# A change to a kernel

A Trainium2 kernel in raw Bass for eight cores. Each change is traced through the code before it is run; then its result is given, and at the end why.

## The inputs

From the reference program:

~~~python
D_MODEL = 2048
BATCH = 16
SEQ = 256
DEPTH = 1
DEC_BATCH = 8
DEC_SEQ = 1024
PAST_LEN = 512
GRID_W = 64
N_HEADS = 16
N_KV_HEADS = 4
HEAD_DIM = 128
ROPE_THETA = 10000.0
Q_BLOCK = 128
N_RET_HEADS = 8
RET_KEY_DIM = 128
RET_VAL_DIM = 256
RET_CHUNK = 128
D_FF = ((8 * D_MODEL // 3 + 255) // 256) * 256
EPS = 1e-6
ATTN_Q = N_HEADS * HEAD_DIM
ATTN_KV = N_KV_HEADS * HEAD_DIM
RET_QK = N_RET_HEADS * RET_KEY_DIM
RET_V = N_RET_HEADS * RET_VAL_DIM
IN_SPLITS = (ATTN_Q, ATTN_KV, ATTN_KV, RET_QK, RET_QK, RET_V, RET_V, D_MODEL, D_MODEL)
IN_OFFSETS = tuple(sum(IN_SPLITS[:i + 1]) for i in range(len(IN_SPLITS) - 1))
N_IN = sum(IN_SPLITS)
kernel_name = 'hybrid_gqa_retention_prefix_dit_step'
def setup_inputs(seed: int = 0) -> dict:
    key = jax.random.key(seed)
    ks = jax.random.split(key, 32)
    f32 = jnp.float32
    def nrm(k, shape, scale):
        return jax.random.normal(k, shape, f32) * scale
    base_decay = jnp.log(2.0 ** (5.0 + jnp.arange(N_RET_HEADS, dtype=f32)) - 1.0)
    return {
        'x_prompt': nrm(ks[0], (BATCH, SEQ, D_MODEL), 1.0),
        'x_sample': nrm(ks[1], (DEC_BATCH, DEC_SEQ, D_MODEL), 1.0),
        'cache_attn_k': nrm(ks[2], (DEC_BATCH, DEPTH, PAST_LEN, N_KV_HEADS, HEAD_DIM), 1.0),
        'cache_attn_v': nrm(ks[3], (DEC_BATCH, DEPTH, PAST_LEN, N_KV_HEADS, HEAD_DIM), 1.0),
        'state_ret_fwd': nrm(ks[4], (DEC_BATCH, DEPTH, N_RET_HEADS, RET_KEY_DIM, RET_VAL_DIM), 0.5),
        'state_ret_bwd': nrm(ks[5], (DEC_BATCH, DEPTH, N_RET_HEADS, RET_KEY_DIM, RET_VAL_DIM), 0.5),
        'c': nrm(ks[6], (DEC_BATCH, D_MODEL), 1.0),
        'c_ctx': nrm(ks[7], (D_MODEL,), 1.0),
        'norm_attn': 1.0 + nrm(ks[8], (DEPTH, D_MODEL), 0.01),
        'norm_ffn': 1.0 + nrm(ks[9], (DEPTH, D_MODEL), 0.01),
        'w_mod': nrm(ks[10], (DEPTH, D_MODEL, 6 * D_MODEL), 0.5 * D_MODEL ** -0.5),
        'b_mod': nrm(ks[11], (DEPTH, 6 * D_MODEL), 0.01),
        'w_in': nrm(ks[12], (DEPTH, D_MODEL, N_IN), D_MODEL ** -0.5),
        'q_norm': 1.0 + nrm(ks[13], (DEPTH, HEAD_DIM), 0.01),
        'k_norm': 1.0 + nrm(ks[14], (DEPTH, HEAD_DIM), 0.01),
        'ret_decay_fwd': base_decay[None, :] + nrm(ks[15], (DEPTH, N_RET_HEADS), 0.01),
        'ret_decay_bwd': base_decay[None, :] + nrm(ks[16], (DEPTH, N_RET_HEADS), 0.01),
        'ret_norm': 1.0 + nrm(ks[17], (DEPTH, RET_V), 0.01),
        'w_branch_attn': nrm(ks[18], (DEPTH, ATTN_Q, D_MODEL), ATTN_Q ** -0.5),
        'w_branch_ret': nrm(ks[19], (DEPTH, RET_V, D_MODEL), RET_V ** -0.5),
        'w_out': nrm(ks[20], (DEPTH, D_MODEL, D_MODEL), D_MODEL ** -0.5),
        'w_ffn_gate': nrm(ks[21], (DEPTH, D_MODEL, D_FF), D_MODEL ** -0.5),
        'w_ffn_up': nrm(ks[22], (DEPTH, D_MODEL, D_FF), D_MODEL ** -0.5),
        'w_ffn_down': nrm(ks[23], (DEPTH, D_FF, D_MODEL), D_FF ** -0.5),
        'final_norm': 1.0 + nrm(ks[24], (D_MODEL,), 0.01),
    }
~~~

## The kernel

This version passes the check below. Parts that the changes do not touch are left out, as marked.

~~~python
import math
from contextlib import ExitStack
import numpy as np
import concourse.bass as bass
import concourse.mybir as mybir
from concourse.bass_utils import run_bass_kernel_spmd
F32 = mybir.dt.float32
BF16 = mybir.dt.bfloat16
I32 = mybir.dt.int32
AF = mybir.ActivationFunctionType
ALU = mybir.AluOpType
AX = mybir.AxisListType
D = 2048
DFF = 5632
EPS = 1e-6
NTOK = 1536
NT = 12
# ... lines 18 to 20 left out
TB_DF, TB_MF, TB_DB, TB_MB, TB_I2, TB_XF, TB_XB, NTB = 0, 128, 256, 384, 512, 640, 768, 896
# ... lines 22 to 27 left out
    "w_in": _w_in_tiles(),
# ... lines 29 to 35 left out
def win_idx(c0):
    if c0 < 3072:
        return 2 * (c0 // 512)
    return 12 + (c0 - 3072) // 256
# ... lines 40 to 56 left out
class Buf:
    __slots__ = ("last_w", "readers", "excl", "by_eng")
    def __init__(self, excl=False):
        self.last_w = None
        self.readers = []
        self.excl = excl
        self.by_eng = {}
# ... lines 64 to 82 left out
class Kern:
# ... lines 84 to 132 left out
    def inherit(self, new, old):
        last = {}
        dmas = []
        for b in old:
            for o in ([b.last_w] if b.last_w is not None else []) + b.readers:
                if o.is_dma:
                    if o not in dmas:
                        dmas.append(o)
                elif o.eng not in last or last[o.eng].idx < o.idx:
                    last[o.eng] = o
        rs = list(last.values()) + dmas
        for b in new:
            b.readers = b.readers + rs
# ... lines 146 to 199 left out
def build():
    nc = bass.Bass("TRN2", target_bir_lowering=False)
    def din(name, shape):
        return nc.dram_tensor(name, list(shape), F32, kind="ExternalInput").ap()
    def dout(name, shape):
        return nc.dram_tensor(name, list(shape), F32, kind="ExternalOutput").ap()
# ... lines 206 to 212 left out
    rtab_d = din("rtab", [128, NTB])
# ... lines 214 to 221 left out
    def wt(nm, idx):
        (_, nk, _, nc_) = TILES[nm][idx]
        o = woffs[nm][idx]
        return wflat[nm][o:o + 128 * nk * nc_].rearrange("(p e) -> p e", p=128)
# ... lines 226 to 231 left out
    ors_d = nc.dram_tensor("ors", [16, 128, NTOK], BF16, kind="Internal").ap()
    grow_d = nc.dram_tensor("grow", [4, D], F32, kind="Internal").ap()
    x1s_d = nc.dram_tensor("x1s", [NTOK, D], F32, kind="Internal").ap()
    with ExitStack() as st0:
        K = Kern(nc, st0)
# ... lines 237 to 261 left out
        def ACT(out, in_, func, reads, writes, scale=1.0, bias=0.0, accum_out=None):
            if accum_out is None:
                K.op("act", lambda: nc.scalar.activation(out=out, in_=in_, func=func, bias=bias, scale=scale), reads, writes)
            else:
                K.op("act", lambda: nc.scalar.activation(out=out, in_=in_, func=func, bias=bias, scale=scale, accum_out=accum_out), reads, writes)
# ... lines 267 to 279 left out
        def RSUM(out, in_, reads, writes):
            K.op("dve", lambda: nc.vector.reduce_sum(out, in_, axis=AX.X), reads, writes)
# ... lines 282 to 285 left out
        def DMA(queue, out, in_, dsem, reads, writes, is_out=False):
            eng = nc.sync if queue == "sp" else nc.gpsimd
            K.dma(queue, lambda: eng.dma_start(out=out, in_=in_), dsem, reads, writes, is_out=is_out)
# ... lines 289 to 306 left out
        lg = sbt("lg", [128, 16], F32)
# ... lines 308 to 311 left out
        ssq = sbt("ssq", [128, 2, 8], F32)
# ... lines 313 to 317 left out
        st4 = sbt("st4", [128, 4, 4], F32)
        nw4 = sbt("nw4", [128, 16], F32)
        HT = (perm[0] + 31) // 32 * 32
        hT = at("hT", HT, [128, 3, 16, 512], BF16)
        WS = HT + 48 * KB
        R = WS + 32 * KB
        ident = ctab[:, CT_ID:CT_ID + 128]
        pbk = [st0.enter_context(nc.psum_tensor(f"pbk{i}", [128, 512], F32)) for i in range(8)]
        pbb = [Buf(excl=True) for _ in range(8)]
# ... lines 327 to 334 stand in the diff
        wrot = [0]
        def wload(parts, s=None):
            if s is None:
                s = wrot[0] % 4
                wrot[0] += 1
            for src, off in parts:
                ne = src.shape[1]
                DMA("pool", wsl[s][:, off:off + ne], src, wsem[s], [], [wbuf[s]])
            return wsl[s], wbuf[s]
        def wview(slot, off, nk, ncol):
            return slot[:, off:off + nk * ncol].rearrange("p (k n) -> p k n", k=nk)
# ... lines 346 to 353 left out
        mb = Buf()
        mb2 = Buf()
        hTb = [[Buf() for _ in range(16)] for _ in range(NT)]
        oasb = [[Buf() for _ in range(3)] for _ in range(16)]
        orsb = [Buf() for _ in range(8)]
        def htile(t, k):
            return hT[:, t // 4, k, (t % 4) * 128:(t % 4 + 1) * 128]
        DMA("sp", ctab[:], ctab_d[:, :], csem, [], [cb])
        DMA("sp", pcol[:], pcols_d[:, :], csem, [], [cb])
        DMA("sp", qkb[:], qkn_d.rearrange("(a d) -> a d", a=2).partition_broadcast(128), csem, [], [cb])
# ... lines 364 to 373 left out
        modq = [c + 8 * i for c in range(8) for i in range(2)] + list(range(16, 48))
        def mod_step(bank, s=None):
            cblk = modq.pop(0)
            slot, wb = wload([(wt("w_mod", cblk), 0)], s)
            wv = wview(slot, 0, 16, 256)
            ab, abb = bank
            mp = ab[:, 0:4].rearrange("p (c w) -> p c w", w=2)
            for j in range(2):
                for k in range(16):
                    MM(mp[:, j, :], wv[:, k, j * 128:(j + 1) * 128], sct[:, k, :], k == 0, k == 15, [wb, mb], [abb])
            tgt = mb if cblk < 16 else mb2
            bm = pcol[:, PC_BMOD + 2 * cblk:PC_BMOD + 2 * cblk + 2].unsqueeze(2).to_broadcast([128, 2, 2])
            TT(modt[:, 2 * cblk:2 * cblk + 2, :], mp, bm, ALU.add, [abb, cb], [tgt])
        def col(t3, j, w):
            return t3[:, j, w:w + 1]
        def acc(bk, bkb, ncols, lhs_fn, rhs_fn, nk, reads_fn, k0=0, ktot=None):
            kt = nk if ktot is None else ktot
# ... lines 391 to 397 stand in the diff
        def xs_of(t):
            return t % 4 if t < 8 else 4 + t % 2
        def xn_of(t):
            return t % 2 if t < 8 else 2 + t % 2
        def x_load(t, after=()):
            s = xs_of(t)
            DMA("sp", xsl[s][:], x_d[t * 128:(t + 1) * 128, :], xsem[s], list(after), [xb[s]])
# ... lines 405 to 410 left out
        def x_trans(t):
            q = xn_of(t)
            for k8 in range(2):
                tb_, tbb = pbk[6 + k8], pbb[6 + k8]
# ... lines 415 to 425 left out
        def modulate(c):
            for w in range(2):
                STT(gsa[:, 2 * c:2 * c + 2, w], modt[:, 16 + 2 * c:18 + 2 * c, w], 1.0, pcol[:, PC_NA + 2 * c:PC_NA + 2 * c + 2],
                    ALU.add, ALU.mult, [mb, cb], [mb])
            for k in (2 * c, 2 * c + 1):
                hs, hbs = hT[:, 0:2, k, :], [hTb[t][k] for t in range(8)]
                if k % 2 == 0:
                    ACT(hs, hs, AF.Identity, hbs + [mb], hbs, scale=col(gsa, k, 0), bias=col(modt, k, 0))
                else:
                    TS(hs, hs, col(gsa, k, 0), col(modt, k, 0), ALU.mult, ALU.add, hbs + [mb], hbs)
# ... lines 436 to 442 left out
        def start_slot():
            n = srot[0]
            srot[0] += 1
            return (4, 5, 6, 0, 1)[n % 5] if n < 10 else (4, 5, 6)[n % 3]
# ... lines 447 to 449 left out
        for t in range(8):
            if t + 1 < 8:
                x_norm(t + 1)
            if t + 4 < 8:
                x_load(t + 4)
            x_trans(t)
# ... lines 456 to 473 stand in the diff
        qTb = [[[Buf() for _ in range(NT)] for _ in range(4)] for _ in range(2)]
        pTb = [Buf() for _ in range(NPT)]
        utb, t2b, qbb, osbb, oSb = ([Buf() for _ in range(n)] for n in (4, 2, 4, 2, 2))
        ssqb, rcpb = [Buf(), Buf()], [Buf(), Buf()]
        oSsem = [K.dsem(f"oS{i}") for i in range(2)]
        tabsem = K.dsem("tab")
        cksem, cvsem = K.dsem("ck"), [K.dsem(f"cv{i}") for i in range(4)]
# ... lines 481 to 487 stand in the diff
            MEMSET(vall[:, kt, :, 128:129], 1.0, [vb[kt]])
        def build_tab(dst, dstb, i):
            nb = qkb[:, i, :].unsqueeze(1).to_broadcast([128, 8, 128])
            TT(dst[:, 0, :, :], qtab[:, 0, :, :], nb, ALU.mult, [qtabb, cb], [dstb])
            for hh in range(2):
                for qq in range(2):
                    o_ = hh * 64 + qq * 32
                    s_ = hh * 64 + (1 - qq) * 32
                    TT(dst[:, 1, :, o_:o_ + 32], qtab[:, 1, :, o_:o_ + 32],
                       qkb[:, i, s_:s_ + 32].unsqueeze(1).to_broadcast([128, 8, 32]), ALU.mult, [qtabb, cb], [dstb])
        build_tab(ktab, ktabb, 1)
        build_tab(qtab, qtabb, 0)
        KO = 6
        def kproj_mm(t, bk, bkb, k0, nk):
# ... lines 502 to 511 stand in the diff
                    x_load(t, [hTb[0][2 * c]])
            for t in range(KO):
                kproj_mm(t, pbk[t], pbb[t], 2 * c, 2)
# ... lines 515 to 517 left out
        def pool_bank(lst, hold=False):
            while lst[brot[0] % len(lst)] in held:
# ... lines 520 to 524 left out
            return pbk[i], pbb[i]
        def release(bk):
            held.difference_update([i for i in range(8) if pbk[i] is bk])
        def z_front(bk, bkb, t, tab, tabb, ni):
            i = zc[0]
# ... lines 530 to 536 stand in the diff
                tt_, ttb = t2[i % 2], t2b[i % 2]
                TT(u3, z3, tab[:, 0, t, :].unsqueeze(1).to_broadcast([128, 4, 128]), ALU.mult, [bkb, tabb], [ub])
                zv = bk[:].rearrange("p (g h q d) -> p g h q d", g=4, h=2, q=2)[:, :, :, ::-1, :]
                ov = tt_[:].rearrange("p (g h q d) -> p g h q d", g=4, h=2, q=2)
                tv = tab[:, 1, t, :].rearrange("p (h q d) -> p h q d", h=2, q=2)
                for hh in range(2):
                    TT(ov[:, :, hh, :, :], zv[:, :, hh, :, :], tv[:, hh, :, :].unsqueeze(1).to_broadcast([128, 4, 2, 32]), ALU.mult,
                       [bkb, tabb], [ttb])
# ... lines 545 to 551 stand in the diff
            return i
        def z_scale(i, t, kout):
            p2 = (i // 2) % 2
            rv = rst[:, p2, (i % 2) * 4:(i % 2) * 4 + 4].unsqueeze(2).to_broadcast([128, 4, 128])
            u3 = ut[i % 4][:].rearrange("p (g d) -> p g d", g=4)
            TT(qb[i % 4][:].rearrange("p (g d) -> p g d", g=4), u3, rv, ALU.mult, [utb[i % 4], ssqb[p2]], [qbb[i % 4]])
            if kout and t >= 8:
                TT(u3, u3, rv, ALU.mult, [utb[i % 4], ssqb[p2]], [utb[i % 4]])
                DMA("sp", nk_d[(t - 8) * 128:(t - 7) * 128, :], ut[i % 4][:], utsem[i % 4], [utb[i % 4]], [], is_out=True)
        def z_trans(i, t, bank, dstT, dstTb):
            tb_, tbb = bank
# ... lines 563 to 609 left out
        ALLB = [0, 1, 2, 3, 4, 5, 6, 7]
        brot[0] = 6
        kg = proj_gen(kpair, range(8), ktab, ktabb, 1, kT, kTb, ALLB, pre=KO, step=16)
        def v_tile(t):
            bk, bkb = pool_bank(ALLB)
            acc(bk, bkb, 512, lambda k: htile(t, k), lambda k: vpair[k // 8][0][:, k % 8, :], 16,
                lambda k: [hTb[t][k], vpair[k // 8][1]])
            src = bk[:].rearrange("p (g d) -> p g d", g=4)
            if t % 2 == 0 or t >= 8:
                CPA(vall[:, t, :, 0:128], src, [bkb], [vb[t]])
            else:
                CPV(vall[:, t, :, 0:128], src, [bkb], [vb[t]])
            if t >= 8:
# ... lines 623 to 629 stand in the diff
        for t in range(8):
            for _ in range(3):
                if not kdone and next(kg, "done") == "done":
# ... lines 633 to 655 left out
        for c in range(4):
            DMA("pool", vall[:, 12 + c, :, 0:128], cv_d[c * 128:(c + 1) * 128, :].rearrange("p (g d) -> p g d", g=4), cvsem[c], [], [vb[12 + c]])
        K.inherit([ckb], [wbuf[5]])
        DMA("pool", cksl[:], ck_d.rearrange("(c p) n -> p c n", p=128), cksem, [], [ckb])
# ... lines 660 to 668 left out
        def ck_trans(c):
            tb_, tbb = pool_bank(ALLB)
# ... lines 671 to 681 left out
        uc = [0]
        pti = [0]
        def attn_gen(g):
# ... lines 685 to 711 left out
            def quad_items(hl, blk, kts, slots):
# ... lines 713 to 733 left out
                def out():
                    tb_, tbb = pool_bank([5, 6, 7])
                    tpv = tb_[:].bitcast(BF16)
                    for i in range(4):
                        TRP(tpv[:, i * 128:(i + 1) * 128], ob_[:, i, :], identb[:], [obb_, cb], [tbb])
                    CPA(oS[un % 2][:], tpv[:, 0:512], [tbb], [oSb[un % 2]])
                    DMA("sp", oas_d[4 * g + hl, :, blk * 512:(blk + 1) * 512], oS[un % 2][:], oSsem[un % 2], [oSb[un % 2]], [oasb[4 * g + hl][blk]])
# ... lines 741 to 744 left out
            def pop(n):
                while pvq and n > 0:
                    kind, f = pvq.pop(0)
                    if kind == "mm":
                        f()
                        n -= 1
                        nmm[0] -= 1
                    elif kind == "nrm":
                        f()
                    else:
                        delayed.append([3, f])
                while pvq and pvq[0][0] != "mm":
                    kind, f = pvq.pop(0)
                    if kind == "nrm":
                        f()
                    else:
                        delayed.append([3, f])
# ... lines 762 to 794 left out
        def weave(main, main_total, fill, fill_total):
            want, got, alive = 0.0, 0.0, True
            for w in main:
                want += w / main_total * fill_total
                while alive and got < want:
                    c = next(fill, None)
                    if c is None:
                        alive = False
                    else:
                        got += c
# ... lines 805 to 829 stand in the diff
        vrb = [[Buf() for _ in range(NT)] for _ in range(2)]
        XFb, XBb, DCb = ([Buf() for _ in range(8)] for _ in range(3))
        kzfb, kzbb, rtabb, tmb = Buf(), Buf(), Buf(), Buf()
        Sfbb, Sbbb = [Buf() for _ in range(NT)], [Buf() for _ in range(NT)]
        S32b = [Buf() for _ in range(6)]
        scsb = [Buf() for _ in range(3)]
        ontb = [Buf() for _ in range(2)]
        orSb = [Buf() for _ in range(2)]
        stb = [Buf(), Buf()]
        ssem = [K.dsem(f"st{i}") for i in range(6)]
        orsem = [K.dsem("orS0"), K.dsem("orS1")]
        rtsem = K.dsem("rtab")
        def v_gen(h, s, zbanks, step):
            pp = h % 2
            slot2, wb2 = wload([(wt("w_in", win_idx(5120 + 256 * h)), 0)], s)
            wv = wview(slot2, 0, 16, 256)
            for t in range(NT):
                bk, bkb = pool_bank(zbanks, True)
                for k0 in range(0, 16, step):
                    acc(bk, bkb, 256, lambda k: htile(t, k), lambda k: wv[:, k, :], step, lambda k: [hTb[t][k], wb2], k0=k0, ktot=16)
                    if k0 + step < 16:
                        yield 0.109 * step
                release(bk)
                if t % 2 == 0:
                    CPA(vr[pp][:, t, :], bk[:, 0:256], [bkb], [vrb[pp][t]])
# ... lines 855 to 862 stand in the diff
                if len(modq):
                    mod_step(pool_bank([5, 6, 7]), 4)
                    yield 0.8
        for g in range(4):
            if g < 3:
                fill = proj_gen(qpairs[g + 1], range(NT), qtab, qtabb, 0, qT[(g + 1) % 2], qTb[(g + 1) % 2], [5, 6, 7],
                                mods=(0, 1, 3, 5, 6, 8, 10), step=4)
                ft = 12 * 3.46 + 6 * 0.45 + 7 * 0.8
            else:
                fill = v01()
                ft = 2 * 20.9 + 1.6
# ... lines 874 to 892 stand in the diff
        def rt8(o):
            return rtab[:, o:o + 128].unsqueeze(1).to_broadcast([128, 8, 128])
        def build_dc():
            TT(DC[:], DC[:], rt8(TB_MF), ALU.mult, DCb + [rtabb], DCb)
# ... lines 897 to 909 stand in the diff
            for w in range(2):
                STT(gsf[:, :, w], modt[:, 64:80, w], 1.0, pcol[:, PC_NF:PC_NF + 16], ALU.add, ALU.mult, [mb2, cb], [mb2])
                for gi, c0 in ((0, 32), (1, 80)):
                    TS(gst3[:, 2 * w + gi, :], modt[:, c0:c0 + 16, w], 0.5 if gi == 0 else 1.0, None, ALU.mult, None, [mb2], [gstb])
            bk, bkb = pbank()
            TRP(bk[0:64, 0:128], gst[:], ident, [gstb, cb], [bkb])
            CPV(gTt[:], bk[0:64, 0:128], [bkb], [gstb])
            DMA("sp", grow_d.rearrange("g (k p) -> (g k) p", p=128), gTt[:], grsem, [gstb], [growb])
        def pbank():
            return pool_bank([0, 1, 5])
# ... lines 920 to 924 left out
        def rproj_gen(h):
            pp = h % 2
# ... lines 927 to 930 left out
            for nb in range(3):
# ... lines 932 to 938 left out
                acc(bk, bkb, 512, lambda k: wqk[:, k, 0:128], lambda k: hT[:, nb, k, :], 16, hr)
                z3 = bk[:].rearrange("p (c t) -> p c t", c=4)
                CPA(qrT[pp][:, blk], bk[:], [bkb], [qrb[pp][nb]])
                TT(qf[pp][:, blk].rearrange("p (c t) -> p c t", c=4), z3, xf, ALU.mult, [bkb, XFb[h]], [qfb[pp][nb]])
                TT(qbw[pp][:, blk].rearrange("p (c t) -> p c t", c=4), z3, xbk, ALU.mult, [bkb, XBb[h]], [qbwb[pp][nb]])
                yield 3.46
            if h == 0:
                build_dc()
# ... lines 947 to 961 stand in the diff
                for c in range(6):
                    cc = 6 * c6 + c
                    TRP(tpv[:, c * 128:(c + 1) * 128], krT[pp][:, cc * 128:(cc + 1) * 128], identb[:], [krb[pp][cc // 4], cb], [tbb])
                src = tpv[:, 0:768].rearrange("p (c d) -> p c d", c=6)
# ... lines 966 to 978 stand in the diff
            def sp_step(s, i):
                c0 = 8 + 2 * s
                sl = 2 + 2 * s
                if i == 0:
                    ab, abb = umm(c0, c0 + 1)
                    CPV(S32[:, sl:sl + 2, :].rearrange("p a b -> p (a b)"), ab[:], [abb], [S32b[sl], S32b[sl + 1]])
                    CPA(Sfb[:, c0 + 1, :], S32[:, sl, :], [S32b[sl]], [Sfbb[c0 + 1]])
                    CPA(Sbb[:, c0, :], S32[:, sl + 1, :], [S32b[sl + 1]], [Sbbb[c0]])
                else:
                    ab, abb = umm(c0 + 1, c0)
                    STT(S32[:, sl, :], S32[:, sl, :], gch[:, h:h + 1], ab[:, 0:256], ALU.mult, ALU.add, [S32b[sl], abb, mb], [S32b[sl]])
                    STT(S32[:, sl + 1, :], S32[:, sl + 1, :], gch[:, 8 + h:9 + h], ab[:, 256:512], ALU.mult, ALU.add,
                        [S32b[sl + 1], abb, mb], [S32b[sl + 1]])
            CPA(Sfb[:, 0, :], S32[:, 0, :], [S32b[0]], [Sfbb[0]])
            CPA(Sbb[:, 7, :], S32[:, 1, :], [S32b[1]], [Sbbb[7]])
            for i in range(7):
                ab, abb = umm(i, 7 - i)
                STT(S32[:, 0, :], S32[:, 0, :], gch[:, h:h + 1], ab[:, 0:256], ALU.mult, ALU.add, [S32b[0], abb, mb], [S32b[0]])
                STT(S32[:, 1, :], S32[:, 1, :], gch[:, 8 + h:9 + h], ab[:, 256:512], ALU.mult, ALU.add, [S32b[1], abb, mb], [S32b[1]])
# ... lines 998 to 1003 stand in the diff
                if i in (4, 5, 6):
                    q = i - 4
                    bk, bkb = bo_bank()
                    for j in range(4):
                        c = q * 4 + j
                        MM(bk[:, j * 128:(j + 1) * 128], krT[pp][:, c * 128:(c + 1) * 128], qrT[pp][:, c * 128:(c + 1) * 128], True, True,
                           [krb[pp][q], qrb[pp][q]], [bkb])
                    TT(scs[q][:].rearrange("p (c t) -> p c t", c=4), bk[:].rearrange("p (c t) -> p c t", c=4),
                       DC[:, h, :].unsqueeze(1).to_broadcast([128, 4, 128]), ALU.mult, [bkb, DCb[h]], [scsb[q]])
                    yield 0.8
            if h + 1 < 8:
                for i, d_ in enumerate((sf_d, sb_d)):
                    DMA("sp", S32[:, i, :], d_[h + 1, :, :], ssem[i], [], [S32b[i]])
            for s in range(2):
                for i, d_ in enumerate((nsf_d, nsb_d)):
                    DMA("sp", d_[s, h, :, :], S32[:, 2 + 2 * s + i, :], ssem[2 + 2 * s + i], [S32b[2 + 2 * s + i]], [], is_out=True)
# ... lines 1020 to 1042 left out
            def apply(cp, st_):
# ... lines 1044 to 1046 left out
                nb_ = [stb[i]]
                y_ = rsqrt(nw[:, i, :], 2, nb_)
                for e2 in range(2):
# ... lines 1050 to 1056 stand in the diff
                        o_ = e * 512 + j * 128
                        TRP(tpv[:, o_:o_ + 128], ont[q % 2][:, j, e * 128:(e + 1) * 128], identb[:], [ontb[q % 2], cb], [tbb])
                for e in range(2):
                    if q == 0:
                        dst, dstb = or0[:, 2 * h + e, :], or0b[2 * h + e]
                    else:
                        dst, dstb = orS[pp][:, e, (q - 1) * 512:q * 512], orSb[pp]
                    STT(dst, tpv[:, e * 512:(e + 1) * 512], pcol[:, PC_RN + 2 * h + e:PC_RN + 2 * h + e + 1],
                        sgT[pp][:, e, q * 512:(q + 1) * 512], ALU.mult, ALU.mult, [tbb, cb, sgb[pp][e][q]], [dstb])
            cur = head(0)
            yield 0.5
            for cp in range(6):
                nx = head(cp + 1) if cp < 5 else None
                stats(cp, cur)
                yield 1.5
                apply(cp, cur)
                yield 2.0
                if cp in (2, 4):
# ... lines 1075 to 1083 stand in the diff
        for h in range(7):
            both(chain_gen(h), rproj_gen(h + 1), rproj_time(h + 1))
            if h == 0:
# ... lines 1087 to 1100 stand in the diff
        tAb, sgab = [[Buf(), Buf()] for _ in range(2)], [Buf(), Buf()]
        sgrb = [[Buf(), Buf()] for _ in range(2)]
        xnnb = [Buf(), Buf()]
        x1b = [[Buf() for _ in range(4)] for _ in range(4)]
        bcgb = Buf()
        tBb = [Buf(), Buf()]
        st4b, nw4b = [Buf() for _ in range(4)], Buf()
        x1sb = [[Buf() for _ in range(4)] for _ in range(3)]
        x1sem = [K.dsem(f"x1{i}") for i in range(4)]
# ... lines 1110 to 1117 stand in the diff
                DMA("sp", oaB[:, 8 * i:8 * i + 8, :], oas_d[8 * i:8 * i + 8, :, b * 512:(b + 1) * 512].rearrange("k p t -> p k t"), ldsem[i],
                    [oasb[k][b] for k in range(8 * i, 8 * i + 8)], oaBb[8 * i:8 * i + 8])
        def load_or(b):
            for i in range(2):
                DMA("sp", orB[:, 8 * i:8 * i + 8, :], ors_d[8 * i:8 * i + 8, :, b * 512:(b + 1) * 512].rearrange("k p t -> p k t"), ldsem[2 + i],
                    [orsb[h] for h in range(4 * i, 4 * i + 4)], orBb[8 * i:8 * i + 8])
# ... lines 1124 to 1172 left out
        def out_proj(b):
            for n in range(4):
                ns = slice(n * 512, (n + 1) * 512)
# ... lines 1176 to 1191 left out
        def x_in(b):
            for t in range(4):
                DMA("sp", x1[:, t, :], x_d[b * 512 + t * 128:b * 512 + (t + 1) * 128, :], x1sem[t], [], x1b[t])
        def x_spill(b):
            for t in range(4):
                DMA("sp", x1s_d[b * 512 + t * 128:b * 512 + (t + 1) * 128, :], x1[:, t, :], x1sem[t], x1b[t], [x1sb[b][t]])
        def h2_front(b, t, y_):
            TS(xnn[t % 2][:], x1[:, t, :], y_[:, t:t + 1], None, ALU.mult, None, x1b[t] + [nw4b], [xnnb[t % 2]])
        def h2_trans(b, t):
            for k8 in range(2):
                tb_, tbb = pbk[6 + k8], pbb[6 + k8]
# ... lines 1203 to 1220 left out
        def tail_steps(b):
# ... lines 1222 to 1232 left out
            yield
        def load_bcg(row):
            DMA("sp", bcg[:], grow_d[row, :].partition_broadcast(128), bcsem, [growb], [bcgb])
        load_oa(0)
        c0 = C_gen(0, True)
        def first14():
            for _ in range(14):
# ... lines 1240 to 1256 stand in the diff
                next(tl)
                x_in_done = False
                for v_ in C_gen(b, False):
                    if v_ is not None and v_[1] >= 1:
                        next(tl, None)
                        if v_[1] == 4:
                            x_in(b)
                            if b == 2:
                                load_bcg(2)
            out_proj(b)
            if b < 2:
                load_oa(b + 1)
# ... lines 1269 to 1283 stand in the diff
            for t in range(4):
                DMA("sp", x1[:, t, :], x1s_d[b * 512 + t * 128:b * 512 + (t + 1) * 128, :], x1sem[t], [x1sb[b][t]], x1b[t])
        def ffn_up(b, tl):
            for ti in range(22):
                slot, wb = wload([(wt("w_g", ti), 0)])
                wv = wview(slot, 0, 16, 256)
                s_ = su[ti % 2]
                hr = lambda k: [hTb[4 * b + i][k] for i in range(4)]
                for e in range(2):
                    bk, bkb = dbank()
                    acc(bk, bkb, 512, lambda k: wv[:, k, e * 128:(e + 1) * 128], lambda k: hT[:, b, k, :], 16, lambda k: [wb] + hr(k))
                    ACT(s_[:, e, :], bk[:], AF.Silu, [bkb], [sub[ti % 2][e]])
                slot, wb = wload([(wt("w_u", ti), 0)])
                wv = wview(slot, 0, 16, 256)
                for e in range(2):
                    ci = 2 * ti + e
                    bk, bkb = dbank()
                    acc(bk, bkb, 512, lambda k: wv[:, k, e * 128:(e + 1) * 128], lambda k: hT[:, b, k, :], 16, lambda k: [wb] + hr(k))
# ... lines 1302 to 1307 stand in the diff
            for n in range(4):
                ns = slice(n * 512, (n + 1) * 512)
                bks = [(pbk[4 * (n % 2) + t], pbb[4 * (n % 2) + t]) for t in range(4)]
                for kc in range(6):
                    nk = 8 if kc < 5 else 4
                    slot, wb = wload([(wt("w_d", 6 * n + kc), 0)])
                    wv = wview(slot, 0, nk, 512)
                    for t in range(4):
                        for kk in range(nk):
                            k = 8 * kc + kk
                            MM(bks[t][0][:], hid[:, k, t * 128:(t + 1) * 128], wv[:, kk, :], k == 0, k == 43, [wb, hidb[k]], [bks[t][1]])
                for t in range(4):
# ... lines 1320 to 1326 stand in the diff
                for i, t in enumerate(ts):
                    STT(x1[:, t, :], x1[:, t, :], y_[:, i:i + 1], bcf[:], ALU.mult, ALU.mult, x1b[t] + [nw4b, bcfb], x1b[t])
                    DMA("sp", y_d[b * 512 + t * 128:b * 512 + (t + 1) * 128, :], x1[:, t, :], x1sem[t], x1b[t], [], is_out=True)
        for b in range(3):
# ... lines 1331 to 1372 left out
def kernel(x_prompt, x_sample, cache_attn_k, cache_attn_v, state_ret_fwd, state_ret_bwd, c, c_ctx,
# ... lines 1374 to 1377 left out
    ctab, rtab, rope = _const_table()
# ... lines 1379 to 1428 left out
~~~

## The check

Each version is built for the chip and then run in the instruction-level simulator with its race detector on. The run must end, and the outputs must be finite and agree with the reference within bounds. A version can fail by a data race, a semaphore race, a deadlock, NaN or inf, wrong values, a read of memory that it has not written, or a refusal by the build. The simulator fills memory that was never written with NaN and refuses most reads of bytes that still belong to an earlier tile.

## Change 1, to the kernel above

~~~diff
--- before.py
+++ after.py
@@ -327,8 +327,8 @@
         def r(name, kb, shape, dt):
             return at(name, R + int(kb * KB), shape, dt)
         wsl = [at(f"wsl{i}", WS + 8 * KB * i, [128, 4096], BF16) for i in range(4)]
-        wsl.append(r("wsl4", 113, [128, 4096], BF16))
-        for i, kb in enumerate((42, 53, 73, 81)):
+        wsl.append(r("wsl4", 112, [128, 4096], BF16))
+        for i, kb in enumerate((43, 54, 74, 82)):
             wsl.append(r(f"wsl{5 + i}", kb, [128, 4096], BF16))
         wbuf = [Buf() for _ in wsl]
         wsem = [K.dsem(f"w{i}") for i in range(len(wsl))]
@@ -391,7 +391,7 @@
             for k in range(k0, k0 + nk):
                 MM(bk[:, 0:ncols], lhs_fn(k), rhs_fn(k), k == 0, k == kt - 1, reads_fn(k), [bkb])
         xsl = [r(f"xsl{i}", 8 * i, [128, D], F32) for i in range(4)] + [at(f"xslp{i}", WS + 8 * KB * (2 + i), [128, D], F32) for i in range(2)]
-        xn = [r("xn0", 91, [128, D], BF16), r("xn1", 95, [128, D], BF16), r("xnp0", 109, [128, D], BF16), r("xnp1", 61, [128, D], BF16)]
+        xn = [r("xn0", 92, [128, D], BF16), r("xn1", 96, [128, D], BF16), r("xnp0", 108, [128, D], BF16), r("xnp1", 62, [128, D], BF16)]
         xb, xsem = [Buf() for _ in range(6)], [K.dsem(f"x{i}") for i in range(6)]
         xnb = [Buf() for _ in range(4)]
         ssb = [Buf() for _ in range(4)]
@@ -456,18 +456,19 @@
             mod_step((pbk[t % 4], pbb[t % 4]), start_slot())
         kT = r("kT", 0, [128, 4, 2048], BF16)
         vall = r("vall", 16, [128, 16, 4, 129], BF16)
-        qtab = r("qtab", 33, [128, 2, 8, 128], F32)
-        qT = [r("qT0", 53, [128, 4, NTOK], BF16), r("qT1", 41, [128, 4, NTOK], BF16)]
+        qtab = r("qtab", 34, [128, 2, 8, 128], F32)
+        qT = [r("qT0", 54, [128, 4, NTOK], BF16), r("qT1", 42, [128, 4, NTOK], BF16)]
         NPT = 26
-        pT = [r(f"pT{i}", 65 + i, [128, 512], BF16) for i in range(NPT)]
-        ktab = r("ktab", 65, [128, 2, 8, 128], F32)
-        sq = r("sq", 91, [128, 512], F32)
-        ut = [r(f"ut{i}", 93 + 2 * i, [128, 512], F32) for i in range(4)]
-        t2 = [r(f"t2{i}", 101 + 2 * i, [128, 512], F32) for i in range(2)]
-        qb = [r(f"qb{i}", 105 + i, [128, 512], BF16) for i in range(4)]
-        osb = [r(f"osb{i}", 109 + i, [128, 4, 128], BF16) for i in range(2)]
-        oS = [r(f"oS{i}", 111 + i, [128, 512], BF16) for i in range(2)]
-        cksl = r("cksl", 41, [128, 4, 512], BF16)
+        pT = [r(f"pT{i}", 66 + i, [128, 512], BF16) for i in range(NPT)]
+        ktab = r("ktab", 66, [128, 2, 8, 128], F32)
+        sq = r("sq", 32.5, [128, 512], BF16)
+        ut = [r(f"ut{i}", 92 + 2 * i, [128, 512], F32) for i in range(4)]
+        t2 = [r(f"t2{i}", 100 + 2 * i, [128, 512], F32) for i in range(2)]
+        qb = [r(f"qb{i}", 104 + i, [128, 512], BF16) for i in range(4)]
+        osb = [r(f"osb{i}", 108 + i, [128, 4, 128], BF16) for i in range(2)]
+        oS = [r(f"oS{i}", 110 + i, [128, 512], BF16) for i in range(2)]
+        cksl = r("cksl", 42, [128, 4, 512], BF16)
+        rtab = r("rtab", 120, [128, NTB], F32)
         kTb = [[Buf() for _ in range(16)] for _ in range(4)]
         vb = [Buf() for _ in range(16)]
         qtabb, ktabb, sqb, ckb = Buf(), Buf(), Buf(), Buf()
@@ -481,7 +482,7 @@
         utsem = [K.dsem(f"ut{i}") for i in range(4)]
         flat = lambda x: [b for y in x for b in y]
         K.inherit(flat(kTb) + vb, xb[0:4])
-        K.inherit([sqb] + utb + t2b, xnb[0:2])
+        K.inherit(utb + t2b, xnb[0:2])
         kpair = wpair("w_in", win_idx(2048), 7)
         DMA("sp", qtab[:], rope_d[:, :, :, :], tabsem, [], [qtabb])
         for kt in range(16):
@@ -502,10 +503,15 @@
             acc(bk, bkb, 512, lambda k: htile(t, k), lambda k: kpair[k // 8][0][:, k % 8, :], nk,
                 lambda k: [hTb[t][k], kpair[k // 8][1]], k0=k0, ktot=16)
         vpair = None
+        def mods_to(n):
+            while 48 - len(modq) < n:
+                mod_step((pbk[6 + len(modq) % 2], pbb[6 + len(modq) % 2]), start_slot())
+        mods_to(2)
+        modulate(0)
         for c in range(8):
-            while 48 - len(modq) < 2 * c + 2:
-                mod_step((pbk[6 + len(modq) % 2], pbb[6 + len(modq) % 2]), start_slot())
-            modulate(c)
+            if c < 7:
+                mods_to(2 * c + 4)
+                modulate(c + 1)
             if c == 4:
                 vpair = wpair("w_in", win_idx(2560), 0)
                 for t in range(8, 10):
@@ -530,7 +536,9 @@
             zc[0] += 1
             u, ub = ut[i % 4], utb[i % 4]
             p2 = (i // 2) % 2
-            ACT(sq[:], bk[:], AF.Square, [bkb], [sqb])
+            for g in range(4):
+                gs = slice(g * 128, (g + 1) * 128)
+                ACT(sq[:, gs], bk[:, gs], AF.Square, [bkb], [sqb, ssqb[p2]], accum_out=ssq[:, p2, (i % 2) * 4 + g:(i % 2) * 4 + g + 1])
             z3 = bk[:].rearrange("p (g d) -> p g d", g=4)
             u3 = u[:].rearrange("p (g d) -> p g d", g=4)
             if t < 8:
@@ -545,7 +553,6 @@
                 TT(u[:], u[:], tt_[:], ALU.add, [ub, ttb], [ub])
             else:
                 TT(u3, z3, qkb[:, ni, :].unsqueeze(1).to_broadcast([128, 4, 128]), ALU.mult, [bkb, cb], [ub])
-            RSUM(ssq[:, p2, (i % 2) * 4:(i % 2) * 4 + 4], sq[:].rearrange("p (g d) -> p g d", g=4), [sqb], [ssqb[p2]])
             if i % 2 == 1:
                 ACT(rst[:, p2, :], ssq[:, p2, :], AF.Ln, [ssqb[p2]], [ssqb[p2]], scale=1.0 / 128, bias=EPS)
                 ACT(rst[:, p2, :], rst[:, p2, :], AF.Exp, [ssqb[p2]], [ssqb[p2]], scale=-0.5)
@@ -623,7 +630,7 @@
                 u, ub = nvst[t % 4], nvb[t % 4]
                 CPV(u[:], bk[:], [bkb], [ub])
                 DMA("sp", nv_d[(t - 8) * 128:(t - 7) * 128, :], u[:], utsem[t % 4], [ub], [], is_out=True)
-        nvst = [r(f"nvst{i}", 53 + 2 * i, [128, 512], F32) for i in range(4)]
+        nvst = [r(f"nvst{i}", 54 + 2 * i, [128, 512], F32) for i in range(4)]
         nvb = [Buf() for _ in range(4)]
         K.inherit(nvb, [wbuf[6]])
         kdone = False
@@ -805,25 +812,24 @@
             if alive:
                 run(fill)
         or0 = r("or0", 0, [128, 16, 512], BF16)
-        PO = (16, 34)
-        qrT = [r(f"qrT{i}", PO[i], [128, NTOK], BF16) for i in range(2)]
-        qf = [r(f"qf{i}", PO[i] + 3, [128, NTOK], BF16) for i in range(2)]
-        qbw = [r(f"qbw{i}", PO[i] + 6, [128, NTOK], BF16) for i in range(2)]
-        krT = [r(f"krT{i}", PO[i] + 9, [128, NTOK], BF16) for i in range(2)]
-        sgT = [r(f"sgT{i}", PO[i] + 12, [128, 2, NTOK], BF16) for i in range(2)]
-        vr = [r(f"vr{i}", 53 + 6 * i, [128, NT, 256], BF16) for i in range(2)]
-        XF = r("XF", 65, [128, 8, 128], F32)
-        XB = r("XB", 69, [128, 8, 128], F32)
-        DC = r("DC", 73, [128, 8, 128], F32)
-        kzf = r("kzf", 77, [128, NT, 128], BF16)
-        kzb = r("kzb", 80, [128, NT, 128], BF16)
-        Sfb = r("Sfb", 83, [128, NT, 256], BF16)
-        Sbb = r("Sbb", 89, [128, NT, 256], BF16)
-        S32 = r("S32", 95, [128, 6, 256], F32)
-        scs = [r(f"scs{i}", 101 + i, [128, 512], BF16) for i in range(3)]
-        ont = [r(f"ont{i}", 104 + 2 * i, [128, 4, 256], BF16) for i in range(2)]
-        orS = [r("orS0", 117, [128, 2, 1024], BF16), r("orS1", 108, [128, 2, 1024], BF16)]
-        rtab = r("rtab", 113, [128, NTB], F32)
+        qrT = [r(f"qrT{i}", (16, 42)[i], [128, NTOK], BF16) for i in range(2)]
+        qf = [r(f"qf{i}", (19, 45)[i], [128, NTOK], BF16) for i in range(2)]
+        qbw = [r(f"qbw{i}", (22, 48)[i], [128, NTOK], BF16) for i in range(2)]
+        krT = [r(f"krT{i}", (25, 51)[i], [128, NTOK], BF16) for i in range(2)]
+        sgT = [r(f"sgT{i}", (28, 70)[i], [128, 2, NTOK], BF16) for i in range(2)]
+        vr = [r(f"vr{i}", 54 + 6 * i, [128, NT, 256], BF16) for i in range(2)]
+        XF = r("XF", 34, [128, 8, 128], F32)
+        XB = r("XB", 38, [128, 8, 128], F32)
+        DC = r("DC", 66, [128, 8, 128], F32)
+        kzf = r("kzf", 76, [128, NT, 128], BF16)
+        kzb = r("kzb", 79, [128, NT, 128], BF16)
+        Sfb = r("Sfb", 82, [128, NT, 256], BF16)
+        Sbb = r("Sbb", 88, [128, NT, 256], BF16)
+        S32 = r("S32", 94, [128, 6, 256], F32)
+        scs = [r(f"scs{i}", 100 + i, [128, 512], BF16) for i in range(3)]
+        ont = [r(f"ont{i}", 103 + 2 * i, [128, 4, 256], BF16) for i in range(2)]
+        orS = [r("orS0", 111, [128, 2, 1024], BF16), r("orS1", 107, [128, 2, 1024], BF16)]
+        tmB = r("tmB", 115, [128, 8, 128], F32)
         or0b = [Buf() for _ in range(16)]
         qrb, qfb, qbwb, krb = ([[Buf() for _ in range(3)] for _ in range(2)] for _ in range(4))
         sgb = [[[Buf() for _ in range(3)] for _ in range(2)] for _ in range(2)]
@@ -855,8 +861,13 @@
                 else:
                     CPV(vr[pp][:, t, :], bk[:, 0:256], [bkb], [vrb[pp][t]])
                 yield 0.109 * step
+        DMA("sp", rtab[:], rtab_d[:, :], rtsem, [], [rtabb])
         def v01():
             K.inherit(flat(vrb), flat(qTb[0]))
+            K.inherit(XFb + XBb, [qtabb])
+            for hh in range(8):
+                ACT(XF[:, hh, :], rtab[:, TB_XF:TB_XF + 128], AF.Exp, [rtabb, mb], [XFb[hh]], scale=lg[:, hh:hh + 1])
+                ACT(XB[:, hh, :], rtab[:, TB_XB:TB_XB + 128], AF.Exp, [rtabb, mb], [XBb[hh]], scale=lg[:, 8 + hh:9 + hh])
             for h in range(2):
                 for x in v_gen(h, 2 + h, [5, 6, 7], 8):
                     yield x
@@ -874,19 +885,15 @@
             weave(attn_gen(g), 104.0, fill, ft)
             if g < 2:
                 qpairs[g + 2] = wpair("w_in", win_idx(512 * (g + 2)), 2 - 2 * (g % 2))
-        attn_bufs = flat(kTb) + vb + [qtabb] + flat(qTb[1])
+        att = flat(kTb) + vb + flat(qTb[1])
+        wk_ = utb + t2b + qbb + osbb + oSb
         K.inherit(or0b, flat(kTb))
-        K.inherit(flat(qrb) + flat(qfb) + flat(qbwb) + flat(krb) + flat(sgb[0]) + flat(sgb[1]), attn_bufs)
-        K.inherit(XFb + XBb + DCb + [kzfb, kzbb] + Sfbb + Sbbb, pTb)
-        K.inherit(Sbbb + S32b + scsb + ontb + orSb + [tmb], [sqb] + utb + t2b + qbb + osbb + oSb)
-        K.inherit([rtabb] + orSb, [wbuf[4]])
-        DMA("sp", rtab[:], rtab_d[:, :], rtsem, [], [rtabb])
+        K.inherit(flat(qrb) + flat(qfb) + flat(qbwb) + flat(krb) + flat(sgb[0]), att + [sqb])
+        K.inherit(DCb + flat(sgb[1]) + [kzfb, kzbb] + Sfbb + Sbbb, pTb)
+        K.inherit(S32b + scsb + ontb + orSb, wk_)
+        K.inherit(orSb + [tmb], [wbuf[4]])
         for i, d_ in enumerate((sf_d, sb_d)):
             DMA("sp", S32[:, i, :], d_[0, :, :], ssem[i], [], [S32b[i]])
-        tmB = r("tmB", 104, [128, 8, 128], F32)
-        for h in range(8):
-            ACT(XF[:, h, :], rtab[:, TB_XF:TB_XF + 128], AF.Exp, [rtabb, mb], [XFb[h]], scale=lg[:, h:h + 1])
-            ACT(XB[:, h, :], rtab[:, TB_XB:TB_XB + 128], AF.Exp, [rtabb, mb], [XBb[h]], scale=lg[:, 8 + h:9 + h])
         for h in range(8):
             ACT(DC[:, h, :], rtab[:, TB_DF:TB_DF + 128], AF.Exp, [rtabb, mb], DCb, scale=lg[:, h:h + 1])
             ACT(tmB[:, h, :], rtab[:, TB_DB:TB_DB + 128], AF.Exp, [rtabb, mb], [tmb], scale=lg[:, 8 + h:9 + h])
@@ -897,13 +904,11 @@
             TT(tmB[:], tmB[:], rt8(TB_MB), ALU.mult, [tmb, rtabb], [tmb])
             TT(DC[:], DC[:], tmB[:], ALU.add, DCb + [tmb], DCb)
             TT(DC[:], DC[:], rt8(TB_I2), ALU.add, DCb + [rtabb], DCb)
-            K.inherit(orSb, [rtabb])
-            K.inherit(ontb, [tmb])
-        gst = r("gst", 52, [128, 64], F32)
-        gTt = r("gTt", 52.25, [64, 128], F32)
+        gst = r("gst", 119, [128, 64], F32)
+        gTt = r("gTt", 119.25, [64, 128], F32)
         growb, gstb = Buf(), Buf()
         grsem = K.dsem("grow")
-        K.inherit([gstb], flat(qTb[1]))
+        K.inherit([gstb], [wbuf[4]])
         def mod_rows():
             assert not modq
             gst3 = gst[:].rearrange("p (g k) -> p g k", g=4)
@@ -947,15 +952,6 @@
             if h >= 2:
                 for x in v_gen(h, None, [0, 1, 5], 16):
                     yield x
-            slot3, wb3 = wload([(wt("w_in", win_idx(7168 + 256 * h)), 0)])
-            wgv = wview(slot3, 0, 16, 256)
-            for e in range(2):
-                for nb in range(3):
-                    bk, bkb = pbank()
-                    acc(bk, bkb, 512, lambda k: wgv[:, k, e * 128:(e + 1) * 128], lambda k: hT[:, nb, k, :], 16,
-                        lambda k: [wb3] + [hTb[4 * nb + i][k] for i in range(4)])
-                    ACT(sgT[pp][:, e, nb * 512:(nb + 1) * 512], bk[:], AF.Silu, [bkb], [sgb[pp][e][nb]])
-                    yield 3.46
             for c6 in range(2):
                 tb_, tbb = pbank()
                 tpv = tb_[:].bitcast(BF16)
@@ -966,13 +962,25 @@
                 TS(kzf[:, 6 * c6:6 * c6 + 6, :], src, zt[:, h:h + 1], None, ALU.mult, None, [tbb, mb], [kzfb])
                 ACT(kzb[:, 6 * c6:6 * c6 + 6, :], src, AF.Identity, [tbb, mb], [kzbb], scale=zt[:, 8 + h:9 + h])
                 yield 0.4
+            slot3, wb3 = wload([(wt("w_in", win_idx(7168 + 256 * h)), 0)])
+            wgv = wview(slot3, 0, 16, 256)
+            for e in range(2):
+                for nb in range(3):
+                    bk, bkb = pbank()
+                    acc(bk, bkb, 512, lambda k: wgv[:, k, e * 128:(e + 1) * 128], lambda k: hT[:, nb, k, :], 16,
+                        lambda k: [wb3] + [hTb[4 * nb + i][k] for i in range(4)])
+                    ACT(sgT[pp][:, e, nb * 512:(nb + 1) * 512], bk[:], AF.Silu, [bkb], [sgb[pp][e][nb]])
+                    yield 3.46
         def rproj_time(h):
             return 12 * 3.46 + 0.8 + (20.9 if h >= 2 else 0.0)
         CHAIN_W = 7 * 1.4 + 4 * 0.8 + 3 * 0.8 + 6 * 3.5 + 3 * 1.0
+        held_last = []
         def chain_gen(h):
             pp = h % 2
             def umm(c, c2):
-                ab, abb = pbk[4], pbb[4]
+                ui = (4, 7)[uc[0] % 2]
+                uc[0] += 1
+                ab, abb = pbk[ui], pbb[ui]
                 MM(ab[:, 0:256], kzf[:, c, :], vr[pp][:, c, :], True, True, [kzfb, vrb[pp][c]], [abb])
                 MM(ab[:, 256:512], kzb[:, c2, :], vr[pp][:, c2, :], True, True, [kzbb, vrb[pp][c2]], [abb])
                 return ab, abb
@@ -998,6 +1006,9 @@
                 CPA(Sfb[:, i + 1, :], S32[:, 0, :], [S32b[0]], [Sfbb[i + 1]])
                 CPA(Sbb[:, 6 - i, :], S32[:, 1, :], [S32b[1]], [Sbbb[6 - i]])
                 yield 1.4
+                if i == 2 and held_last:
+                    held_last.pop()()
+                    yield 0.8
                 if i in (1, 2, 3, 4):
                     sp_step((i - 1) // 2, (i - 1) % 2)
                     yield 0.8
@@ -1050,7 +1061,7 @@
                     o_ = bo[:, e2 * 256:(e2 + 1) * 256]
                     TS(ont[q % 2][:, 2 * i + e2, :], o_, mv[:, i, e2, 0:1], y_[:, e2:e2 + 1], ALU.subtract, ALU.mult, [bob] + nb_, [ontb[q % 2]])
             def out(q):
-                tb_, tbb = pbk[7], pbb[7]
+                tb_, tbb = pbank()
                 tpv = tb_[:].bitcast(BF16)
                 for e in range(2):
                     for j in range(4):
@@ -1075,9 +1086,13 @@
                     out(cp // 2 - 1)
                     yield 1.0
                 cur = nx
-            out(2)
-            yield 0.5
-            DMA("sp", ors_d[2 * h:2 * h + 2, :, 512:NTOK].rearrange("e p t -> p e t"), orS[pp][:], orsem[pp], [orSb[pp]], [orsb[h]])
+            def last():
+                out(2)
+                DMA("sp", ors_d[2 * h:2 * h + 2, :, 512:NTOK].rearrange("e p t -> p e t"), orS[pp][:], orsem[pp], [orSb[pp]], [orsb[h]])
+            if h < 6:
+                held_last.append(last)
+            else:
+                last()
         def both(main, fill, ft):
             weave(main, CHAIN_W, fill, ft)
         run(rproj_gen(0))
@@ -1087,14 +1102,14 @@
                 mod_rows()
         oaB = r("oaB", 16, [128, 16, 512], BF16)
         orB = or0
-        mT = r("mT", 34, [128, 16, 512], BF16)
-        tA = [r(f"tA{i}", (53, 113)[i], [128, 2, 512], F32) for i in range(2)]
-        xnn = [r(f"xnn{i}", 57 + 4 * i, [128, D], BF16) for i in range(2)]
-        sga = r("sga", 65, [128, 2, 512], F32)
-        sgr = [r(f"sgr{i}", 69 + 4 * i, [128, 2, 512], F32) for i in range(2)]
-        x1 = r("x1", 77, [128, 4, D], F32)
-        bcg = r("bcg", 109, [128, D], F32)
-        tB = [r(f"tB{i}", 117 + 2 * i, [128, 512], F32) for i in range(2)]
+        mT = r("mT", 60, [128, 16, 512], BF16)
+        tA = [r(f"tA{i}", (54, 119)[i], [128, 2, 512], F32) for i in range(2)]
+        xnn = [r(f"xnn{i}", (42, 119)[i], [128, D], BF16) for i in range(2)]
+        sga = r("sga", 34, [128, 2, 512], F32)
+        sgr = [r(f"sgr{i}", (38, 115)[i], [128, 2, 512], F32) for i in range(2)]
+        x1 = r("x1", 76, [128, 4, D], F32)
+        bcg = r("bcg", 46, [128, D], F32)
+        tB = [r(f"tB{i}", 111 + 2 * i, [128, 512], F32) for i in range(2)]
         oaBb = [Buf() for _ in range(16)]
         orBb = or0b
         mTb = [Buf() for _ in range(16)]
@@ -1110,8 +1125,9 @@
         ldsem = [K.dsem(f"ld{i}") for i in range(4)]
         bcsem = K.dsem("bcg")
         K.inherit(oaBb, qrb[0] + qfb[0] + qbwb[0] + krb[0] + flat(sgb[0]))
-        K.inherit(tAb[0] + sgab + flat(sgrb), vrb[0] + XFb + XBb + DCb)
-        K.inherit(tAb[1], [rtabb])
+        K.inherit(tAb[0], vrb[0])
+        K.inherit(sgab + sgrb[0], XFb + XBb)
+        K.inherit(sgrb[1] + tAb[1], [tmb, gstb, rtabb])
         K.inherit(tBb, [orSb[0]])
         def load_oa(b):
             for i in range(2):
@@ -1240,17 +1256,15 @@
                 next(c0)
                 yield 3.46
         weave(chain_gen(7), CHAIN_W, first14(), 14 * 3.46)
-        K.inherit(mTb, qrb[1] + qfb[1] + qbwb[1] + krb[1] + flat(sgb[1]))
-        K.inherit(xnnb, flat(vrb))
-        late_bufs = [kzfb, kzbb] + Sfbb + Sbbb + S32b + scsb + ontb + orSb + [tmb, rtabb]
-        K.inherit(flat(x1b) + [bcgb], late_bufs)
+        K.inherit(mTb, vrb[1] + DCb + flat(sgb[1]))
+        K.inherit([xnnb[0], bcgb], qrb[1] + qfb[1] + qbwb[1] + krb[1])
+        K.inherit(flat(x1b), [kzfb, kzbb] + Sfbb + Sbbb + S32b + scsb + ontb + orSb)
         dense_banks[0] = [0, 1, 2, 3, 4, 5]
         x_in(0)
-        bcg_done = False
+        load_bcg(0)
         for v_ in c0:
-            if v_ == ("cg", 1):
-                K.inherit([bcgb], tAb[1])
-                load_bcg(0)
+            pass
+        K.inherit([xnnb[1]], tAb[1])
         for b in range(3):
             if b > 0:
                 tl = tail_steps(b - 1)
@@ -1269,15 +1283,17 @@
                 load_or(b + 1)
             x_spill(b)
         hid = r("hid", 0, [128, 44, 512], BF16)
-        bcf = r("bcf", 44, [128, D], F32)
-        su = [r(f"su{i}", 65 + 2 * i, [128, 2, 512], BF16) for i in range(2)]
+        bcf = r("bcf", 60, [128, D], F32)
+        su = [r(f"su{i}", 68 + 2 * i, [128, 2, 512], BF16) for i in range(2)]
         hidb = [Buf() for _ in range(44)]
         bcfb = Buf()
         sub = [[Buf(), Buf()] for _ in range(2)]
         bcfsem = K.dsem("bcf")
-        K.inherit(hidb, orBb + oaBb + mTb)
-        K.inherit([bcfb], mTb + [gstb])
-        K.inherit(flat(sub), sgab)
+        K.inherit(hidb, orBb + oaBb + sgab + flat(sgrb))
+        K.inherit([bcfb] + flat(sub), mTb)
+        junk = [r(f"junk{i}", 58 + i, [128, 512], BF16) for i in range(2)]
+        junkb = [Buf(), Buf()]
+        K.inherit(junkb, vrb[0])
         DMA("sp", bcf[:], fnr_d.partition_broadcast(128), bcfsem, [], [bcfb])
         load_bcg(1)
         def x1_in(b):
@@ -1302,6 +1318,8 @@
                     TT(hid[:, ci, :], bk[:], s_[:, e, :], ALU.mult, [bkb, sub[ti % 2][e]], [hidb[ci]])
                 if tl is not None and ti >= 1:
                     next(tl, None)
+                    if ti == 12:
+                        K.inherit(hidb[42:44], [xnnb[0]])
                 if ti == 12:
                     x1_in(b)
         def ffn_down(b):
@@ -1320,7 +1338,7 @@
                     tb2, tb2b = tmpf()
                     TT(tb2[:], bks[t][0][:], bcg[:, ns], ALU.mult, [bks[t][1], bcgb], [tb2b])
                     TT(x1[:, t, ns], x1[:, t, ns], tb2[:], ALU.add, [x1b[t][n], tb2b], [x1b[t][n]])
-                    ACT(xnn[t % 2][:, ns], x1[:, t, ns], AF.Square, [x1b[t][n]], [st4b[t], xnnb[t % 2]], accum_out=st4[:, t, n:n + 1])
+                    ACT(junk[t % 2][:], x1[:, t, ns], AF.Square, [x1b[t][n]], [st4b[t], junkb[t % 2]], accum_out=st4[:, t, n:n + 1])
         def y_out(b):
             for ts in ((0, 1), (2, 3)):
                 y_ = row_rstd(list(ts))
~~~

### Trace

**Step 1. Inventory.** Offsets are KB from `R`.
- Slots: `wsl4` 112-120; `wsl5..8` 43, 54, 74, 82.
- `xn`: 92, 96, 108, 62.
- Attention: `qtab` 34, `qT` 54/42, `pT`/`ktab` 66, `sq` bf16 at 32.5, `ut` 92, `t2` 100, `qb` 104, `osb` 108, `oS` 110, `cksl` 42, new early `rtab` 120.
- `sqb` leaves one inherit. `mods_to` moves modulation one block ahead.
- `z_front`: four Square ops with `accum_out` replace `RSUM`.
- `nvst` 54. Retention tiles are re-placed; `XF`/`XB` are built inside `v01`. Inherit lists, `gst`, `gTt` change.
- `rproj_gen`: the gate block moves after the `kzf`/`kzb` block.
- `umm` alternates banks 4/7, `out` uses `pbank()`, and `last()` is deferred through `held_last`.
- Final phase and FFN tiles are re-placed; new `junk`; `hidb[42:44]` inherits late.

**Step 2. Start phase.** `xsl0..3` end at 32 and `vall` takes 16·4·129·2 = 16512 B, to 32.125. `sq` at 32.5-33.5 touches neither, so dropping `sqb` from the inherit loses nothing. `xn0/xn1` 92-100 equal `ut0..3`, inherited. `nvst` 54-62 equals `wsl6`, with `K.inherit(nvb, [wbuf[6]])`. `cksl` 42-46 meets `wsl5`, inherited. `rtab` 120-123.5 starts where `wsl4` ends.

**Step 3. Does modulation still see its columns?** `modulate(c)` needs 2c+2 steps. `mods_to(2)` precedes `modulate(0)`; in trip c, `mods_to(2*c+4)` precedes `modulate(c+1)`. Trip 3 gives 10 steps for block 4; trip 6 gives 16 for block 7; trip 7 does nothing. Slots 0/1 come only for n < 10, and `vpair` takes them at c == 4, after 12 steps. Open K sums sit in banks 0-5, later mod steps in 6/7.

**Step 4. Sum of squares.** `ssq[:, p2, (i%2)*4+g]` covers 8 columns over two tiles. Ln at odd i reads them with `[ssqb[p2]]`, which the Square ops now write. This is ACT after ACT, and a semaphore is needed there in general; Ln to Exp on `rst` already depends on the same tracking. `K.op` is not printed. `accum_out` is fp32 while the discarded output is bf16, as in the earlier `xnn`/`st4` call, so the operand form is legal.

**Step 5. XF/XB over qtab.** `qtab` is last read by the fill of g=2, which `weave` drains with `run(fill)`. The `v01` body starts at g=3, inherits `[qtabb]`, and reads `rtabb`, whose DMA was traced earlier. Attention g=3 reads `qT1` at 42-54, disjoint from 34-42.

**Step 6. Retention overlaps.** Half 0 is 16-34 over `vall` and `sq`: `att + [sqb]`. Half 1 is 42-54 over `qT1`, in `att`. `DC` 66, `sgT1` 70, `kzf` 76, `kzb` 79, `Sfb` 82-88 lie on `pT`. `S32` 94-100, `scs` 100-103, `ont` 103-107, `orS1` 107-111 lie on `wk_`; `orS0` 111-115 is on `oS1` and `wsl4`, both inherited. `tmB` 115-119 and `gst` 119 inherit `wbuf[4]`.
`Sbb` is 88-94, yet `pT` ends at 92: its chunks 8..11 lie on `ut0`, and `Sbbb` inherits only `pTb`. A race? Writers there are `CPA(Sbb[:, c0, :], S32[...])` for c0 = 8 and 10. That copy waits for `S32b[sl+1]`, written by a late VectorE `CPV`. The last `ut0` accesses are VectorE `TT`s of the q projection, and the Trainium skill's PSUM page calls the VectorE queue strict FIFO. The increment counted is on that later instruction, so the earlier ones are behind it. The K-output DMA that read `ut0` was awaited by the next `ut0` write. The missing inherit is covered by the `S32b` dependency.

**Step 7. kzf moved earlier: overwritten under the running chain?** `rproj_gen(h+1)` now writes the single `kzf`/`kzb` before the gates, while `chain_gen(h)` reads them up to `umm(6, 1)`.
h=0: main weight before i=6 is 6·1.4 + 4·0.8 + 2·0.8 = 13.2; want = 13.2/39.4·42.32 = 14.2. The kz block starts after 6·3.46 = 20.76. Five fill segments are out, none of them kz.
h=1..6: up to 0.8 more gives 14.0, want 22.5; kz starts after 20.76 + 20.93 = 41.7. The last read is emitted first.

**Step 8. Deferred last().** It reads `ont[0]`, `sgT[pp]`, writes `orS[pp]`. In `chain_gen(h+1)` it pops at i == 2, after weight 1.4+1.4+0.8+1.4 = 5.0, want 8.0. `rproj_gen(h+2)` writes the same `sgT[pp]` only past 42. `ont` is next written by `apply(0)`, after the i loop. Heads 0..5 defer; chain 6 pops head 5's and runs its own at once. Thus `load_oa(0)` and `K.inherit(tBb, [orSb[0]])` see completed records.

**Step 9. Banks.** `umm` results are consumed before a yield, so alternating 4 and 7 is safe against the next `umm`. `out` takes 0/1/5; printed `rproj_gen` segments finish with their bank before yielding. `bo_bank` and `C_gen` bodies are left out.

**Step 10. Final phase.** `tA0` 54-58 on `vr0`; `sga` 34 on `XF`; `sgr0` 38 on `XB`; `sgr1` 115 on `tmB`; `tA1` 119-123 on `gst`/`rtab`: all inherited. After chain 7, `mT` 60-76 takes `vrb[1] + DCb + sgb[1]`; `xnn0` 42-46 and `bcg` 46-54 take half 1; `x1` 76-108 takes `kzf` through `orSb`.
`xnn1` equals `tA1`. Would `C_gen(1)` write `tA1` over it? In the passing code `bcg` 109-117 covered `tA1` 113-117 from `("cg", 1)` on, and row 0 stayed live through block 1. So `tA1` serves only the start of block 0, and `K.inherit([xnnb[1]], tAb[1])` follows that.

**Step 11. FFN.** `hid` 0-44 covers `orB`, `oaB`, `sga`, `sgr0` and 2 KB of `xnn0`. Chunks 42/43 are written at ti=21; the inherit comes at ti=12. In block loops `x_in` at cg 4 needs the tail finished with `x1`, so the tail is short and is over by ti=12. `ffn_down` now uses `junk` 58-60, on old `vr0`, inherited. Bytes 32-34 last held `sgT0` data read by VectorE; TensorE waits for these reads before it reuses their bank, and VectorE waits for later TensorE work before it writes `hid`. `bcf` 60-68 and `su` 68-72 inherit `mTb`.

**Step 12. Space.** The highest end moves from 121 to 123.5. 48 + 32 + 123.5 KB = 208384 B above `HT`; about 208 KB is usable, leaving about 4,400 B for permanent tiles. Their full list is left out, so the total cannot be formed.

**Step 13. Weighing.** No printed line shows a fault. The riskiest access is `Sbb` chunks 8 and 10 over `ut0`, closed by the `S32b` read of the copy; next is the early `kzf` write, closed by the weave counts. The space margin and unseen bank users remain. The forecast is a pass.

Verdict before the run: it passes the check (chance of passing: 80 in 100).

### Result

The version passed the check.

## Why change 1 passed

A near version read memory that it had not written, or went out of bounds:

~~~text
RuntimeError: Attempt to read data for sbuf tensor sb_sgT0_104_146 (id: 109) accessed memory that's potentially conflicting with
  - sb_oaB_126_168 (line 247, 
~~~

From that version to this one:

~~~diff
--- before.py
+++ after.py
@@ -1090,5 +1090,5 @@
                 out(2)
                 DMA("sp", ors_d[2 * h:2 * h + 2, :, 512:NTOK].rearrange("e p t -> p e t"), orS[pp][:], orsem[pp], [orSb[pp]], [orsb[h]])
-            if h < 7:
+            if h < 6:
                 held_last.append(last)
             else:
~~~

The likeliest place to break was `held_last`. `last()` runs `out(2)`, which reads `sgT[pp]`. Deferred, it is traced in the next head's chain at `i == 2`.

For heads 0 to 5 nothing new takes those bytes in between. The gate block of `rproj_gen(h + 2)` comes after its k-block transposes, well past that point.

Head 6 is different. Its `sgT0` lies at 28-34 KB and `oaB` at 16-32, so they share 28-32. `load_oa(0)` is traced before `weave(chain_gen(7), ...)`. `K.inherit(oaBb, ... + flat(sgb[0]))` copies only the writer and readers recorded so far. `if h < 6` sends head 6 to `else: last()`, so its `sgT0` read is traced before the inherit and the load has to wait for it.

The near version's `if h < 7` leaves head 6's `last()` in the list until `chain_gen(7)`. Its read of `sgT0` then comes after `oaB` owns the bytes. The message names exactly `sb_sgT0` and `sb_oaB`; that head 6's `out(2)` is the reader is inferred from the code. In the kernel before the change, `out(2)` ran inside its own chain.

The deciding rule comes from the code, and the message confirms it: `K.inherit` sees only accesses already traced. On a chip the load could overwrite the gates before they are read (not run).

The trace in hindsight. Step 8 decided it: "Heads 0..5 defer; chain 6 pops head 5's and runs its own at once", with `load_oa(0)` drawn as the consequence. It did not name the shared 28-32 KB, and the last step ranked `Sbb` over `ut0` and the early `kzf` write as riskier.

The recounts hold: 13.2 and 14.2, 14.0 and 22.5, 20.76 and 41.7, 5.0 and 8.0, 208384 and about 4,400.

Steps 4, 7, 9, 11 and 12 rested partly on left-out lines: `K.op`, the k projection, `bo_bank` and `C_gen`, the tail's length, the permanent tiles. The pass settles for the checker that the space fits and that the banks, the `Sbb` write and the `kzf` order raise no fault. It proves nothing about the chip.

To carry over. When a tile's last reader is deferred into a later loop trip, check the final trips: each deferred read must still be traced before the `inherit` and the load that hand its bytes to the next phase's tile.
